# A change to a kernel

A Trainium2 kernel in raw Bass. Each change is traced through the code before it is run; then its result is given, and at the end why.

## The inputs

From the reference program:

~~~python
D_MODEL = 1024
BATCH = 1
SEQ = 256
DEPTH = 2
N_MIXERS = 4
N_MEM = 256
EPS = 1e-6
NEG = -1e30
D_FF = ((8 * D_MODEL // 3 + 255) // 256) * 256
POOL_WINDOWS = (2, 4, 8, 16)
POOL_GROUP = D_MODEL // len(POOL_WINDOWS)
NSA_HEADS = 16
NSA_KV_HEADS = 4
NSA_HEAD_DIM = D_MODEL // NSA_HEADS
NSA_CMP_BLOCK = 32
NSA_CMP_STRIDE = 16
NSA_SEL_BLOCK = 64
NSA_N_SELECT = 16
NSA_WINDOW = 512
NSA_CMP_HIDDEN = 4 * NSA_HEAD_DIM
NSA_Q_BLOCK = 64
NSA_KV_WIDTH = NSA_KV_HEADS * NSA_HEAD_DIM
NSA_FORCE = 1e4
NSA_IN_WIDTH = D_MODEL + 6 * NSA_KV_WIDTH + 3 * NSA_HEADS
GLA_HEADS = 4
GLA_DK = D_MODEL // 2 // GLA_HEADS
GLA_DV = D_MODEL // GLA_HEADS
GLA_GATE_RANK = 16
GLA_TAU = 16.0
GLA_CHUNK = 64
GLA_IN_WIDTH = 2 * GLA_HEADS * GLA_DK + 2 * GLA_HEADS * GLA_DV + GLA_GATE_RANK
CONV_WIDTH = 31
XATTN_HEADS = 4
XATTN_HEAD_DIM = D_MODEL // XATTN_HEADS
F32 = jnp.float32
DEPTH_2 = 1
HEAD_DIM = 64
DIFF_HEADS = 4
DIFF_V_DIM = 2 * HEAD_DIM
DSA_HEADS = 4
DSA_LATENT = 128
def setup_inputs(seed=0):
    out = dict(first_inputs(seed))
    for name, value in second_inputs(seed + 1).items():
        if name != "x":
            out[name + "_2"] = value
    return out
def setup_inputs(seed=0):
    import zlib
    import numpy as np
    out = dict(_drawn_inputs(seed))
    spreads = {}
    factors = {'ffn1_norm': 3.989,
     'mix_norm': 3.039,
     'xattn_norm': 8.0,
     'mem_norm': 8.0,
     'ffn2_norm': 5.268,
     'pool_b': 2.711,
     'norm_mix_2': 4.531,
     'gate_b_2': 8.0,
     'diff_lambda_2': 6.101,
     'diff_subln_2': 8.0,
     'dsa_kv_norm_2': 8.0,
     'norm_mlp_2': 3.582}
    for name, (base, spread) in spreads.items():
        noise = np.random.default_rng([zlib.crc32(name.encode()), seed]).standard_normal(out[name].shape)
        drawn = base * np.exp(spread * noise) if base else spread * noise
        out[name] = __import__('jax').numpy.asarray(drawn.astype(out[name].dtype))
    for name, factor in factors.items():
        out[name] = (out[name] * factor).astype(out[name].dtype)
    return out
~~~

## The kernel

This version passes the check below. Parts that the changes do not touch are left out, as marked.

~~~python
import math
from contextlib import ExitStack
import numpy as np
import concourse.bass as bass
from concourse import mybir
F32 = mybir.dt.float32
F32R = mybir.dt.float32r
ALU = mybir.AluOpType
ACT = mybir.ActivationFunctionType
AX = mybir.AxisListType.X
P = 128
D = 1024
S = 256
# ... lines 14 to 73 left out
def build(nc, A, out):
    ds = bass.ds
    with ExitStack() as ctx:
# ... lines 77 to 93 left out
        zero = sb("zero", [P, 512], F32R)
        small = sb("small", [P, 64])
        ps = ctx.enter_context(nc.psum_tensor("ps", [P, 8, 512], F32))
# ... lines 97 to 125 left out
        hot_in, dist_made, dist_out, skew_in = (sem(n) for n in ("hot_in", "dist_made", "dist_out", "skew_in"))
# ... lines 127 to 254 left out
        def _(sp):
# ... lines 256 to 286 left out
            class Sp:
# ... lines 288 to 365 left out
                def skip(self, *_):
# ... lines 367 to 428 left out
        def _(pool):
            stages, steps = Count(), Count()
            squares = Count()
            def enter():
                if stages.n:
                    pool.wait_ge(stage_act, stages.n)
                    pool.wait_ge(stage_dve, stages.n)
                stages.next()
# ... lines 437 to 586 left out
            pool.memset(zero.bitcast(F32)[:, :], 0.0).then_inc(zero_made, 1)
# ... lines 588 to 590 left out
        def _(act):
# ... lines 592 to 594 left out
            def enter(updates_x=False):
                if stages.n:
                    act.wait_ge(stage_dve, stages.n)
                    act.wait_ge(stage_act, stages.n)
                stages.next()
                fresh[0] = updates_x
                x_updates.next(int(updates_x))
# ... lines 602 to 642 left out
            class Act:
                def norm(self, m, mem=False, turn=True, keep=False, modulate=False):
# ... lines 645 to 664 left out
                    if m in (9, 12):
                        for n, bank in enumerate((4, 5, 6, 7) if m == 9 else (6, 7, 2, 3)):
                            self.keep_mod(6 * (m == 12) + n, bank)
# ... lines 668 to 741 left out
                def keep_mod(self, n, bank):
                    c = mod_order[n % 6]
                    act.wait_ge(ada_summed, n + 1)
                    act.activation(mod[:, 512 * c:512 * c + 512], ps[:, bank, :], ACT.Copy).then_inc(mod_kept, 1)
# ... lines 746 to 1063 left out
        def _(dve):
# ... lines 1065 to 1067 left out
            def enter():
                if stages.n:
                    dve.wait_ge(stage_dve, stages.n)
                    dve.wait_ge(stage_act, stages.n)
                stages.next()
# ... lines 1073 to 1124 left out
            class Dve:
# ... lines 1126 to 1158 left out
                def lower_rows(self, banks):
                    for b, bank in enumerate(banks):
                        t, k = b // 2, 4 * (b % 2)
                        at = (slice(None), slice(k, k + 4), slice(t * P, (t + 1) * P))
                        lower(b, aT_hi[at], aT_lo[at], ps[:, bank, :].rearrange("p (k n) -> p k n", k=4))
# ... lines 1164 to 1484 left out
                def index_top(self, t, rounds):
                    for _ in range(rounds):
# ... lines 1487 to 1641 left out
                                step(last)
                    leave()
                    next_slabs()
                def mlp(self):
                    enter()
                    rounds = 8
                    ub, db, fb = list(uses.n), list(done.n), c_ffn.n
                    with dve.Fori(0, rounds - 1) as i:
                        split(0, ub[0] + i + 1)
                        self.mlp_round(i, fb)
                        split(1, ub[1] + i + 1)
                        self.mlp_turned(i, fb)
                        split(2, ub[2] + i + 1)
                        split(3, ub[3] + i + 1)
                    for s in range(4):
                        uses.n[s] += rounds - 1
                    self.mlp_round(rounds - 1, fb)
                    split(0)
                    split(1)
                    self.mlp_turned(rounds - 1, fb)
                    for s in range(4):
                        done.n[s] += (rounds + 1, rounds + 1, rounds - 1, rounds - 1)[s]
                    dve.wait_ge(consumed[1], done.n[1])
                    dve.wait_ge(mod_kept, 12)
                    for t in range(T):
                        y = xn[:, t, :]
                        step(dve.tensor_tensor(y.rearrange("p (c n) -> p c n", c=2), ps[:, 2 * t:2 * t + 2, :],
                                               out_gate.rearrange("p (c n) -> p c n", c=2), ALU.mult))
                        last = dve.tensor_tensor(x[:, t, :], x[:, t, :], y, ALU.add)
                        if t == 0:
                            last.then_inc(x_half, 1)
                    leave()
                def mlp_round(self, i, fb):
                    for t in range(T):
                        dve.wait_ge(silu_made, 2 * (fb + i) + t + 1)
                        dve.tensor_tensor(hs[:, t, :], hs[:, t, :], ps[:, 4 + t, :], ALU.mult).then_inc(hid_made, 1)
                def mlp_turned(self, i, fb):
                    dve.wait_ge(hT_hi_made, fb + i + 1)
                    dve.tensor_tensor(hT_lo[:, :, :], ps[:, 6:8, :].rearrange("p b (k n) -> p (b k) n", k=2), hT_hi[:, :, :],
                                      ALU.subtract).then_inc(hT_made, 1)
            program(Dve())
        @block.tensor
        def _(pe):
            stages, uses = Count(), Uses()
            c_turned, c_ffn = Count(), Count()
            units, groups, chunk_no = Count(), Count(), Count()
            def enter():
                if stages.n:
                    pe.wait_ge(stage_act, stages.n)
                    pe.wait_ge(stage_dve, stages.n)
                stages.next()
            def parts(o, lh, ll, rh, rl, start, stop):
                pe.matmul(o, lh, rl, start=start, stop=False, skip_group_check=True)
                pe.matmul(o, ll, rh, start=False, stop=False, skip_group_check=True)
                return pe.matmul(o, lh, rh, start=False, stop=stop, skip_group_check=True)
            def chunk(pair, n, outs):
                before = chunk_no.next() - 2
                if before >= 0:
                    pe.wait_ge(act_evac, before)
                    pe.wait_ge(dve_evac, before)
                for s in range(2):
                    pe.wait_ge(lo_ready[pair + s], uses.next(pair + s))
                for j, (kind, *a, o) in enumerate(outs):
                    for k in range(KD):
                        s, r = k // 4, k % 4
                        if kind == "N":
                            t, c, m = a
                            tok = slice(t * P, (t + 1) * P)
                            last = parts(o, aT_hi[:, k, tok], aT_lo[:, k, tok], whi[:, pair + s, r * n + c:r * n + c + m],
                                         wlo[:, pair + s, r * n + c:r * n + c + m], k == 0, k == KD - 1)
                        else:
                            c, m = a
                            last = parts(o, whi[:, pair + s, r * n + c:r * n + c + m],
                                         wlo[:, pair + s, r * n + c:r * n + c + m], aT_hi[:, k, :], aT_lo[:, k, :],
                                         k == 0, k == KD - 1)
                        if j == len(outs) - 1 and r == 3:
                            last.then_inc(consumed[pair + s], 1)
            def rows(b):
                return [("N", t, 0, 512, ps[:, b + t, :]) for t in range(T)]
            def turned(b):
# ... lines 1722 to 1727 stand in the diff
                    if normed is not None and b % 2 == 0:
                        pe.wait_ge(rows_normed, normed + t + 1)
                    for k in range(4):
                        f = 4 * (b % 2) + k
                        last = pe.transpose(ps[:, banks[b], P * k:P * k + P], xn[:, t, P * f:P * f + P], ident)
                    last.then_inc(rows_turned, 1)
            def sum_parts(n, bank):
                c = mod_order[n % 6]
                pe.wait_ge(ada_ready, 4 if n < 6 else 7)
# ... lines 1737 to 1747 stand in the diff
                        sum_parts(11, 7)
                    if turn:
                        turn_rows(2 * m)
                        c_turned.next(4)
                def kv(self, l):
                    if l == 0:
                        enter()
                    else:
                        pe.wait_ge(aT_made, c_turned.n)
                    for c in range(4):
                        if l and c == 1:
                            enter()
                        if c == 3:
                            turn_rows(2 * (5 * l + 1), (2, 3, 6, 7))
                            c_turned.next(4)
                        chunk(2 * (c % 2), 512, turned(bank()) if c < 2 else rows(bank()))
                def ffn(self, w_in, w_out, mem=False, last=False):
                    stages.next()
                    rows_ready = c_turned.n - 4
                    rounds = FF // HI
                    ub, fb = list(uses.n), c_ffn.n
                    def up(i):
                        for s in range(2):
                            pe.wait_ge(lo_ready[s], ub[s] + i + 1)
                            h, lw = (w[:, s, :].rearrange("p (k n) -> p k n", k=4) for w in (whi, wlo))
                            for t in range(T):
                                if type(i) is int and i == 0:
                                    pe.wait_ge(aT_made, rows_ready + 2 * t + s + 1)
                                tok = slice(t * P, (t + 1) * P)
                                for r in range(4):
                                    k = 4 * s + r
                                    last = parts(ps[:, 4 + t, :], aT_hi[:, k, tok], aT_lo[:, k, tok], h[:, r, :],
                                                 lw[:, r, :], k == 0, k == KD - 1)
                                if s == 1 and t == 0:
                                    last.then_inc(gate_half, 1)
                            last.then_inc(consumed[s], 1)
                    def turn(i):
                        for t in range(T):
                            pe.wait_ge(hid_made, 2 * (fb + i) + t + 1)
                            for k in range(2):
                                last = pe.transpose(ps[:, 6, S * k + P * t:S * k + P * t + P],
                                                    hs[:, t, HI + P * k:HI + P * k + P], ident)
                        last.then_inc(hid_turned, 1)
                    def down(i, stop, slot=2):
                        pe.wait_ge(lo_ready[slot], ub[2] + i + 1 if slot == 2 else uses.next(3))
                        pe.wait_ge(hT_made, fb + i + 1)
                        if mem and stop:
                            turn_rows(None, (4, 5, 7, 6), (3,))
                            c_turned.next(4)
                        h, lw = (w[:, slot, :].rearrange("p (k c n) -> p k c n", k=2, c=2) for w in (whi, wlo))
                        for t in range(T):
                            tok = slice(t * P, (t + 1) * P)
                            for c in range(2):
                                for k in range(2):
                                    last = parts(ps[:, 2 * t + c, :], hT_hi[:, k, tok], hT_lo[:, k, tok],
                                                 h[:, k, c, :], lw[:, k, c, :], False, stop and k == 1)
                        last.then_inc(consumed[slot], 1)
                    if last:
                        pe.wait_ge(mod_kept, 4)
                    up(0)
                    pe.wait_ge(act_evac, chunk_no.n)
                    pe.wait_ge(dve_evac, chunk_no.n)
                    for b in range(4):
                        pe.matmul(ps[:, b, :], zero[:, 0:P], zero[:, :], start=True, stop=False, skip_group_check=True)
                    turn(0)
                    with pe.Fori(1, rounds) as i:
                        up(i)
                        down(i - 1, False)
                        turn(i)
                    if mem:
                        turn_rows(10, (4, 5, 7, 6), (0, 1, 2))
                    if last:
                        pe.wait_ge(hot_in, 48)
                        pe.wait_ge(mask_row, 1)
                        sum_parts(4, 4)
                        pe.matmul(ps[0:12, 7, 0:384], rel, hot, start=True, stop=True).then_inc(dist_made, 1)
                    down(rounds - 1, True, 3)
                    if last:
                        sum_parts(5, 5)
                    for s in range(3):
                        uses.n[s] += rounds - s // 2
                    c_ffn.next(rounds)
                def pool(self):
                    enter()
                    pe.wait_ge(mix_in, 48)
                    for b in range(4):
                        for j in range(2):
                            k = 2 * b + j
                            o = ps[:, b, S * j:S * j + S]
                            pe.matmul(o, xn[:, 0, P * k:P * k + P], band[:, k // 2, 0:S], start=True, stop=False)
                            last = pe.matmul(o[:, P:S], xn[:, 1, P * k:P * k + P], band[:, k // 2, S:S + P],
                                             start=False, stop=True)
                        last.then_inc(rows_turned, 1)
                    pe.wait_ge(aT_made, c_turned.next(4))
                    pe.wait_ge(lo_ready[2], uses.next(2))
                    h, lw = (w[:, 2, :].rearrange("p (k n) -> p k n", n=256) for w in (whi, wlo))
                    for t in range(T):
                        tok = slice(t * P, (t + 1) * P)
                        for g in range(4):
                            o = ps[:, 4 + 2 * t + g // 2, 256 * (g % 2):256 * (g % 2) + 256]
                            for k in range(2 * g, 2 * g + 2):
                                last = parts(o, aT_hi[:, k, tok], aT_lo[:, k, tok], h[:, k, :], lw[:, k, :],
                                             k % 2 == 0, k % 2 == 1)
                    last.then_inc(consumed[2], 1)
                def query(self, l):
                    enter()
                    for c in range(2):
                        chunk(2 * c, 512, turned(bank()))
                def cross(self, l):
                    enter()
                    def score(u):
                        h, t = u // 2, u % 2
                        if u >= 3:
                            pe.wait_ge(exped, units.n + u - 2)
                        for j in range(2):
                            last = pe.matmul(ps[:, u % 3, 0:S], qT[:, 2 * h + j, t * P:(t + 1) * P], kT[:, 2 * h + j, :],
                                             start=j == 0, stop=j == 1)
                        last.then_inc(scored, 1)
                    def turn(u):
                        U = units.n + u
                        pe.wait_ge(weighed, U + 1)
                        if u >= 2:
                            pe.wait_ge(probs_kept, U - 1)
                        for m in range(2):
                            last = pe.transpose(ps[:, 3 + u % 2, P * m:P * m + P], Pb[u % 3][:, P * m:P * m + P], ident)
                        last.then_inc(probs_turned, 1)
                    def values(h):
                        pe.wait_ge(probs_kept, units.n + 2 * h + 2)
                        if h >= 2:
                            pe.wait_ge(o_kept, groups.n + h - 1)
                        for j in range(2):
                            for m in range(2):
                                last = pe.matmul(ps[:, 6 + h % 2, S * j:S * j + S],
                                                 vm[:, m, 256 * h + P * j:256 * h + P * j + P], PTc(h)[:, m, :],
                                                 start=m == 0, stop=m == 1)
# ... lines 1883 to 1888 stand in the diff
                        turn(u)
                        if u % 2 == 0 and u:
                            values(u // 2 - 1)
                    values(3)
                    units.next(8)
                    groups.next(4)
                def project(self, w, gated=False, part=None):
                    enter()
                    if gated:
                        turn_rows()
                        pe.wait_ge(aT_made, c_turned.next(4))
                    for c in range(2):
                        chunk(2 * c, 512, rows(bank()))
                    if part == 0:
                        pe.wait_ge(act_evac, chunk_no.n - 1)
                        pe.wait_ge(dve_evac, chunk_no.n - 1)
                    if part is not None:
                        for n, at in enumerate((6, 7, 2, 3) if part else (4, 5, 6, 7)):
                            sum_parts(6 * part + n, at)
                def nsa_inputs(self):
                    enter()
                    for c in range(6):
                        b = bank()
                        if c == 2:
                            pe.wait_ge(pos_in, 16)
                            pe.wait_ge(dve_evac, chunk_no.n - 1)
                            pe.transpose(ps[:, b + 2, 0:32], pos_rows, ident[0:32, 0:32])
                        chunk(2 * (c % 2), 512, turned(b))
                    chunk(0, 512, rows(bank()))
                    b = bank()
                    chunk(2, 48, [("N", t, 0, 256, ps[:, b + t, 0:256]) for t in range(T)])
                def nsa_compress(self):
                    enter()
                    for v in range(2):
                        pe.wait_ge(aT_made, c_turned.next())
                        for s in range(2):
                            pe.wait_ge(lo_ready[2 * v + s], uses.next(2 * v + s))
                        for j in range(16):
                            s, c = 2 * v + j // 8, CMP_HID * (j % 8)
                            r = slice(960 * v + 60 * j, 960 * v + 60 * j + P)
                            last = parts(ps[:, v, 0:CMP_HID], aTf_hi[:, r], aTf_lo[:, r], whi[:, s, c:c + CMP_HID],
                                         wlo[:, s, c:c + CMP_HID], j == 0, j == 15)
                            if j % 8 == 7:
                                last.then_inc(consumed[s], 1)
                    for v in range(2):
                        pe.wait_ge(gelu_made, v + 1)
                        for h in range(2):
                            last = pe.transpose(ps[:, 4 + v, 64 * h:64 * h + 60], hid_rows[v][:, P * h:P * h + P],
                                                ident[0:60, 0:60])
                        last.then_inc(cmp_hid_turned, 1)
                    pe.wait_ge(w2_in, 48)
                    pe.wait_ge(cmp_hid_kept, 1)
                    for h in range(2):
                        last = pe.matmul(ps[:, 2, 0:60], w2k[:, h, :], hidT[:, 0, h, :], start=h == 0, stop=h == 1)
                    last.then_inc(cmp_made, 1)
                    pe.wait_ge(cmp_hid_kept, 2)
                    for g in range(4):
                        for h in range(2):
                            last = pe.matmul(ps[0:N_CMP, 3, 64 * g:64 * g + 64], hidT[:, 1, h, N_CMP * g:N_CMP * g + N_CMP],
                                             w2v[:, h, :], start=h == 0, stop=h == 1)
                    last.then_inc(cmp_made, 1)
                def nsa_attend(self):
                    enter()
                    def score(u):
                        g, t, r = u // 8, u // 4 % 2, u % 4
                        half, w = slice(64 * (r % 2), 64 * (r % 2) + 64), P * (t + 1)
                        if u >= 3:
                            pe.wait_ge(maxed, units.n + u - 2)
                        q = qT[half, 2 * g + r // 2, t * P:(t + 1) * P]
                        pe.matmul(ps[:, u % 3, 0:w], q, ksT[half, g, 0:w], start=True, stop=True)
                        pe.matmul(ps[:, u % 3, w:2 * w], q, kwT[half, g, 0:w], start=True, stop=True).then_inc(scored, 1)
                    def turn(u):
                        U, t = units.n + u, u // 4 % 2
                        pe.wait_ge(weighed, U + 1)
                        if u >= 2:
                            pe.wait_ge(probs_kept, U - 1)
                        for m in range(2 * (t + 1)):
                            last = pe.transpose(ps[:, 3 + u % 2, P * m:P * m + P], Pb[u % 3][:, P * m:P * m + P], ident)
                        last.then_inc(probs_turned, 1)
                    def values(gi, half):
                        g, t = gi // 2, gi % 2
                        pe.wait_ge(probs_kept, units.n + 4 * gi + 4)
                        pe.wait_ge(cmp_kept, gi + 1)
                        if gi >= 2:
                            pe.wait_ge(o_kept, groups.n + gi - 1)
                        o = ps[64 * half:64 * half + 64, 6 + gi % 2, 0:256]
                        pe.matmul(o, vcmp[:, 64 * g:64 * g + 64], nsaPc[gi % 2][0:N_CMP, half::2, :], start=True, stop=False)
                        for j, v in enumerate((vs, vw)):
                            for m in range(t + 1):
                                c = P * (j * (t + 1) + m)
                                last = pe.matmul(o, v[:, m, 64 * g:64 * g + 64], nsaP[gi % 2][:, half::2, c:c + P],
                                                 start=False, stop=j == 1 and m == t)
                        if half == 1:
                            last.then_inc(pv_done, 1)
                    def turn_cmp(gi):
                        g, t = gi // 2, gi % 2
                        pe.wait_ge(cmp_weighed, 1)
                        if gi:
                            pe.wait_ge(cmp_kept, gi)
                        for r in range(4):
                            last = pe.transpose(ps[0:N_CMP, 5, P * r:P * r + P], cmpP[:, t, 4 * g + r, :], ident)
                        last.then_inc(cmp_turned, 1)
                    for t in range(T):
                        for h in range(NSA_H):
                            half, c = slice(64 * (h % 2), 64 * (h % 2) + 64), 16 * (NSA_H // 2 * t + h // 2)
                            last = pe.matmul(ps[:, 6 + h % 2, c:c + N_CMP], qT[half, h // 2, t * P:(t + 1) * P],
                                             kcT[half, N_CMP * (h // 4):N_CMP * (h // 4) + N_CMP], start=True, stop=True)
                            if t == T - 1 and h >= NSA_H - 2:
# ... lines 1997 to 2002 stand in the diff
                        turn(u)
                        if u % 4 == 2:
                            turn_cmp(u // 4)
                        if u % 4 < 2 and u >= 4:
                            values(u // 4 - 1, u % 4)
                    for half in range(2):
                        values(7, half)
                    units.next(32)
                    groups.next(8)
                def wide_inputs(self):
                    stages.next()
                    pe.wait_ge(aT_made, c_turned.n)
                    pe.wait_ge(mod_kept, 6)
                    def index_scores(t):
                        w = P * (t + 1)
                        for h in range(8):
                            r = slice(32 * (h % 4), 32 * (h % 4) + 32)
                            pe.matmul(ps[:, index_bank[h % 4], w * (h // 4):w * (h // 4) + w],
                                      iqT[r, h // 4, t * P:(t + 1) * P], ikT[r, 0:w], start=True, stop=True,
                                      tile_position=(32 * (h % 4), 0))
                        pe.drain().then_inc(index_scored, 1)
                    for c in range(10):
                        b = bank()
                        if c == 1:
                            chunk(2, 392, [("T", P * j, P, ps[:, b, S * j:S * j + S]) for j in range(2)]
                                  + [("T", 256, P, ps[:, b + 1, 0:S])]
                                  + [("N", t, 384, 256, ps[:, b + 2 + t, 0:256]) for t in range(T)])
                        else:
                            chunk(2 * (c % 2), 512, turned(b) if c in (7, 8) else rows(b))
                        if c == 2:
                            pe.wait_ge(act_evac, chunk_no.n - 1)
                            pe.wait_ge(dve_evac, chunk_no.n - 1)
                            index_scores(1)
                        if c == 5:
                            pe.wait_ge(index_read, 1)
                            index_scores(0)
                def turn_bias(self, b):
                    enter()
                    pe.wait_ge(skew_in, 16 * (b + 1))
                    for j in range(2):
                        last = pe.matmul(ps[:, 4 + j, :], cst[:, C_FLIP:C_FLIP + P], skew[:, 2 * j:2 * j + 2, :],
                                         start=True, stop=True)
                    last.then_inc(bias_turned, 1)
                def diff_bias(self):
                    self.turn_bias(0)
                def turn_probs(self, u, t, b, depth=2, banks=2):
                    U = units.n + u
                    pe.wait_ge(weighed, U + 1)
                    if u >= banks:
                        pe.wait_ge(probs_kept, U + 1 - banks)
                    for m in range(t + 1):
                        last = pe.transpose(ps[:, b, P * m:P * m + P], Pb[u % depth][:, P * m:P * m + P], ident)
                    last.then_inc(probs_turned, 1)
                def diff(self):
                    enter()
                    def score(u):
                        h, t = u // 2, u % 2
                        if u >= 3:
                            pe.wait_ge(maxed, units.n + u - 2)
                        for j in range(2):
                            half = slice(64 * j, 64 * j + 64)
                            last = pe.matmul(ps[:, 2 * (u % 3) + j, 0:P * (t + 1)], aqT[half, h, t * P:(t + 1) * P],
                                             akT[half, h, 0:P * (t + 1)], start=True, stop=True)
                        last.then_inc(scored, 1)
                    def values(u):
                        h, t = u // 2, u % 2
                        pe.wait_ge(probs_kept, units.n + u + 1)
                        if u >= 1:
                            pe.wait_ge(o_hi, 16 + u)
                        for m in range(t + 1):
                            last = pe.matmul(ps[:, 7, 0:P], diff_PT[u % 2][:, P * m:P * m + P], av[:, m, P * h:P * h + P],
                                             start=m == 0, stop=m == t)
                        last.then_inc(pv_done, 1)
                    score(0)
                    score(1)
                    for u in range(8):
                        if u + 2 < 8:
                            score(u + 2)
                        self.turn_probs(u, u % 2, 6, depth=3, banks=1)
                        if u:
# ... lines 2083 to 2086 left out
                def sparse_inputs(self):
                    enter()
                    chunk(0, 512, turned(bank()))
                    b = bank()
# ... lines 2091 to 2097 left out
                    chunk(0, 512, turned(bank()))
# ... lines 2099 to 2181 left out
                def mlp(self):
# ... lines 2183 to 2222 left out
                    for b in range(4):
                        pe.matmul(ps[:, b, :], zero[:, 0:P], zero[:, :], start=True, stop=False, skip_group_check=True)
# ... lines 2225 to 2251 left out
~~~

## The check

Each version is built for the chip and then run in the instruction-level simulator with its race detector on. The run must end, and the outputs must be finite and agree with the reference within bounds. A version can fail by a data race, a semaphore race, a deadlock, NaN or inf, wrong values, a read of memory that it has not written, or a refusal by the build. The simulator fills memory that was never written with NaN and refuses most reads of bytes that still belong to an earlier tile.

## Change 1, to the kernel above

~~~diff
--- before.py
+++ after.py
@@ -1722,6 +1722,9 @@
                 return [("T", 128 * j, 128, ps[:, b + j // 2, 256 * (j % 2):256 * (j % 2) + 256]) for j in range(4)]
             def bank():
                 return half_of_banks(chunk_no.n)
+            def keep_clock(n, bank=7):
+                for _ in range(n):
+                    pe.matmul(ps[:, bank, :], zero[:, 0:P], zero[:, :], start=True, stop=True, skip_group_check=True)
             def turn_rows(normed=None, banks=range(4), some=range(4)):
                 for b in some:
                     t = b // 2
@@ -1737,11 +1740,18 @@
                 pe.matmul(ps[:, bank, :], ones, ada_parts[n // 6][:, c, :], start=True, stop=True).then_inc(ada_summed, 1)
             class Pe:
                 def head(self):
+                    keep_clock(26)
                     enter()
                     turn_rows(20)
                     c_turned.next(4)
                 def norm(self, m, mem=False, turn=True, keep=False, modulate=False):
-                    enter()
+                    if m in (4, 7, 8):
+                        keep_clock(20)
+                    enter()
+                    if m == 3:
+                        keep_clock(10)
+                    if m == 9:
+                        keep_clock(8, 2)
                     if m == 12:
                         pe.wait_ge(mod_kept, 10)
                         sum_parts(10, 6)
@@ -1883,6 +1893,7 @@
                         last.then_inc(pv_done, 1)
                     score(0)
                     score(1)
+                    keep_clock(12, 5)
                     for u in range(8):
                         if u + 2 < 8:
                             score(u + 2)
@@ -1997,6 +2008,7 @@
                                 last.then_inc(cmp_scored, 1)
                     score(0)
                     score(1)
+                    keep_clock(30, 5)
                     for u in range(32):
                         if u + 2 < 32:
                             score(u + 2)
~~~

### Trace

1. The diff, in order.
 - `keep_clock(n, bank=7)` is new: n matmuls of `zero[:, 0:P]` by `zero[:, :]` into `ps[:, bank, :]`, `start=True`, with no wait and no increment.
 - `head`: 26 into bank 7, before `enter()`.
 - `norm`: m in (4, 7, 8), 20 into bank 7 before `enter()`; m=3, 10 into bank 7 after it; m=9, 8 into bank 2 after it.
 - `cross`: 12 into bank 5 after two scores.
 - `nsa_attend`: 30 into bank 5 after two scores.

2. Operand legality. `zero` is `[P, 512]` F32R. The new call has the form of ffn's `pe.matmul(ps[:, b, :], zero[:, 0:P], zero[:, :], ...)`. 128 stationary columns and 512 fp32 outputs fill exactly one 2 KiB bank, which is a legal single-bank output.

3. Is `zero` written before its first read? `pool.memset(zero.bitcast(F32)...).then_inc(zero_made, 1)` writes it. The PE wait is not printed. Numbering by m: `kv` turns m=1 and 6, the `mem` ffn turns 5, and `head` turns rows 20 and 21, so m=10. The first `keep_clock` is therefore at m=3, after the first ffn has already read `zero`. Whatever orders that read on PE also comes before these matmuls.

4. `cross`. Scores use `u % 3`, banks 0-2; turns use `3 + u % 2`, banks 3-4; values use 6-7. Bank 5 has no user in this stage, and `enter()` waits for both evacuating engines on earlier stages. No reader remains, for u=0, 3 or 7.

5. `nsa_attend`. Bank 5 also serves `turn_cmp`, first at u=2. The 30 dummy writes precede it on PE; the Trainium skill states that matmuls start and complete in program order. Readers need `cmp_turned`, raised only after those transposes. `nsa_compress` used bank 5 for v=1, but `enter()` closes that. The zero region of each dummy is bank 5 alone, so scores in banks 0-2 and 6-7 keep their data and bits.

6. Norms after `enter()`. m=3 follows the pool mixer, which writes bank 7 at t=1, g=2 and 3; `enter()` waits for its evacuation. m=9 follows `project(part=0)`, whose sums 0-3 sit in banks 4-7 and are read by ACT's `keep_mod` in norm 9. Bank 2 avoids all four, and the later `turn_rows(18)` overwrites bank 2 in PE order.

7. Norms before `enter()`. Does an earlier stage still read bank 7? m=4 and m=8 follow projections whose `rows(bank())` covers two banks of each half, reaching 5 at most if a half begins at 0 or 4; the helper is left out. Their own `enter()` drained `cross` or the mixer. m=7 follows layer 1's first ffn: up uses 4-5, turn uses bank 6 (columns to 511), down uses 0-3. The preceding `kv` turned rows into bank 7 for b=3, but `up(0)` at s=1, t=1 waits `aT_made >= rows_ready + 4`. Bank 7 appears free there.

8. `head`. Rows 20 and 21 follow the final ffn of the first program, `last=True`. That ffn issues `pe.matmul(ps[0:12, 7, 0:384], rel, hot, ...).then_inc(dist_made, 1)`, then `down(rounds - 1, True, 3)`, then `sum_parts(5, 5)`. The result in bank 7 must be copied out by ACT or DVE, since PSUM is unreachable by DMA. Next on PE come 26 writes to bank 7.

9. What might hold them behind that copy? `down` waits `lo_ready[3]` and `hT_made >= fb + 16`. The last `hT_hi`/`hT_lo` depends on `hid_turned`, raised by `turn(15)` before the distance matmul, so this wait does not imply the copy. `sum_parts(5, 5)` waits `ada_ready >= 4`, which concerns inputs. `enter()` in head, with stage waits on ACT and DVE, comes only after the 26 matmuls.

10. The copy's exact line is left out. It would be ordered only if it stood ahead of the last `hT` work on the same engine, and no printed line shows that. Otherwise PE's write and the reader of bank 7 are unordered: a collision in quadrant 0, and zeros over unread distances. The Trainium skill warns that two engines on one bank and quadrant at once raise PSUM_COLLISION, without arbitration.

11. Weighing. The bank 5 and bank 2 uses close, and the pre-`enter()` norms appear to close. The head burst reuses the one bank holding a live result from the stage it has not yet waited for. The forecast is a data race on bank 7, with doubt only over where the unseen copy stands.

Verdict before the run: it fails with a data race (chance of passing: 38 in 100).

### Result

The version failed with a data race.

~~~text
PsumBankConflict: PSUM bank conflict (core 0): PE WRITE(ps) and the earlier Activation READ(ps) both use PSUM bank 7, partitions 0-31, and nothing orders them: the earlier instruction is Activation instruction #566 and engine PE is only synchronized with Activation instructions through #563.
Prior Instruction I-2301 : ACT Activation wait:S[dist_made]>=1 out=[dt.float32@area_set+9728:[[14000, 12], [1, 384]]] in=[dt.float32@ps_set+3584:[[4096, 12], [1, 384]], 0, 1, 0] func=ActivationFunctionType.Copy  update:S[dist_made]++1
Current Instruction I-9137 :  PE Matmult out=[dt.float32@ps_set+3584:[[4096, 128], [1, 512]]] in=[dt.float32r@zero_set:[[512, 128], [1, 512]], dt.float32r@zero_set:[[512, 128], [1, 128]]] start_tensor_calc=True stop_tensor_calc=True tile_size=(128, 128) tile_position=(0, 0) 
~~~

## Trying a fix

Steps 8 to 10 found this. Instruction #566 is the Activation Copy of ps[0:12, 7, 0:384], behind dist_made; I-9137 is a matmul of head's keep_clock(26), with PE ordered only through #563. The burst needs a bank free after the last down. Bank 6 is: down's hT_made wait follows its hid_turned readers.

~~~diff
--- before.py
+++ after.py
@@ -1741,5 +1741,5 @@
             class Pe:
                 def head(self):
-                    keep_clock(26)
+                    keep_clock(26, 6)
                     enter()
                     turn_rows(20)
~~~

Bank 6 last holds turn(15) of the final ffn. The last down already waits for hT_made, which likely follows both the hT_hi and the hT_lo reads, as in the printed mlp code. sum_parts use banks 4 and 5, and the distances stay in 7. No wait or count is added, so no deadlock is brought in. The remaining risk is an unprinted reader of bank 6, or a later fault hidden so far. Chance of passing: 90 in 100.

The patched version passed the check.

The run confirms that bank 6 is free for head's burst in this check; the patched version was not run on a chip. The patch cures the fault, adds no wait and keeps all 26 matmuls ahead of `enter()`. The forecast's "turn(15)" is false: `D_FF` is 2816, so with HI at 256 the last is turn(10). That bank 6's readers precede `hT_made` was guessed from left-out ffn lines. No printed place needs the same mend.

## Why change 1 failed

The rule comes from the Trainium skill's PSUM page: engines must be kept apart by semaphores per bank and quadrant, not per address. PE's own program order does not hold its writes behind another engine's read. Before the change, `enter()` stood ahead of head's first PSUM write.

A chip could be harmed (not run), if the copy and the burst met in time: the page gives an unarbitrated `PSUM_COLLISION` and spoiled reads, and a burst ahead of the copy would overwrite the distances with zeros.

The trace in hindsight. Steps 8 to 10 decided it. Step 9 miscounts: its "`hT_made >= fb + 16`" and "`turn(15)`" should be fb + 11 and turn(10). `D_FF` is 2816, and two 128-wide transposes give HI = 256, taking FF as `D_FF`, since both definitions are left out. The argument survives, because the last turn still precedes the distance matmul. Step 11 calls bank 7 "the one bank holding a live result"; that is false, since the last `down` leaves its results in banks 0-3 and the two `sum_parts` calls write banks 4 and 5 just ahead of the burst. Step 10 rested on the left-out copy; the message settles its engine and that PE was not ordered behind it. Steps 3, 6 and 7 place the norms by inference, and step 7 assumes where the halves begin. The other bursts remain in the patched version, which passed the check.

To carry over. When matmuls are added ahead of a stage's wait, check whether another engine may still read or write their PSUM bank in the same quadrants, and whether a wait already passed on PE covers that access.
